# A change to a kernel

A Trainium2 kernel in raw Bass. Each change is traced through the code before it is run; then its result is given, and at the end why.

## The inputs

From the reference program:

~~~python
D_MODEL = 1024
BATCH = 1
SEQ = 256
DEPTH = 2
CTX_LEN = 256
GRID_W = 64
EPS = 1e-6
MLA_HEADS = 4
MLA_Q_RANK = 256
MLA_KV_RANK = 128
MLA_NOPE = 64
MLA_ROPE = 32
MLA_V = 64
ROPE_BASE = 10000.0
Q_BLOCK = 128
NA_HEADS = 4
NA_DIM = 64
NA_KR = 8
NA_KC = 16
ML_HEADS = 4
ML_QK = 64
ML_V = 128
ML_CHUNK = 128
N_EXPERTS = 16
D_EXPERT = 1024
EC_FACTOR = 2
MLA_W = MLA_HEADS * MLA_V
NA_W = NA_HEADS * NA_DIM
ML_W = ML_HEADS * ML_V
IN_SIZES = (MLA_Q_RANK, MLA_KV_RANK, MLA_ROPE,
            NA_W, NA_W, NA_W,
            ML_HEADS * ML_QK, ML_HEADS * ML_QK, ML_W, ML_W, 4 * ML_HEADS,
            3 * D_MODEL)
D_IN = sum(IN_SIZES)
kernel_name = 'hybrid_mla_natten_mlstm_ecmoe_diffusion'
_drawn_inputs = setup_inputs
def setup_inputs(seed: int = 0) -> dict:
    key = jax.random.key(seed)
    ks = iter(jax.random.split(key, 32))
    nrm = lambda shape, scale: jax.random.normal(next(ks), shape, jnp.float32) * scale
    L, D = DEPTH, D_MODEL
    f_bias = jnp.linspace(3.0, 6.0, ML_HEADS)
    gate_base = jnp.concatenate([jnp.zeros(ML_HEADS), f_bias, jnp.zeros(ML_HEADS), f_bias])
    return {
        'x': nrm((BATCH, SEQ, D), 1.0),
        'c': nrm((BATCH, D), 1.0),
        'ctx': nrm((BATCH, CTX_LEN, D), 1.0),
        'c_ctx': nrm((D,), 1.0),
        'w_mod': nrm((L, D, 6 * D), 0.5 * D ** -0.5),
        'b_mod': nrm((L, 6 * D), 0.02),
        'g_pre1': 1.0 + nrm((L, D), 0.02),
        'g_post1': 1.0 + nrm((L, D), 0.02),
        'g_pre2': 1.0 + nrm((L, D), 0.02),
        'g_post2': 1.0 + nrm((L, D), 0.02),
        'w_in': nrm((L, D, D_IN), D ** -0.5),
        'g_q': 1.0 + nrm((L, MLA_Q_RANK), 0.02),
        'g_kv': 1.0 + nrm((L, MLA_KV_RANK), 0.02),
        'w_uq': nrm((L, MLA_Q_RANK, MLA_HEADS, MLA_NOPE + MLA_ROPE), MLA_Q_RANK ** -0.5),
        'w_ukv': nrm((L, MLA_KV_RANK, MLA_HEADS, MLA_NOPE + MLA_V), MLA_KV_RANK ** -0.5),
        'rpb': nrm((L, NA_HEADS, 2 * NA_KR - 1, 2 * NA_KC - 1), 0.1),
        'b_ml_gates': gate_base + nrm((L, 4 * ML_HEADS), 0.1),
        'g_ml': 1.0 + nrm((L, ML_W), 0.02),
        'w_br_mla': nrm((L, MLA_W, D), MLA_W ** -0.5),
        'w_br_na': nrm((L, NA_W, D), NA_W ** -0.5),
        'w_br_ml': nrm((L, ML_W, D), ML_W ** -0.5),
        'w_out': nrm((L, D, D), D ** -0.5),
        'w_router': nrm((L, D, N_EXPERTS), D ** -0.5),
        'w_e1': nrm((L, N_EXPERTS, D, D_EXPERT), D ** -0.5),
        'w_e3': nrm((L, N_EXPERTS, D, D_EXPERT), D ** -0.5),
        'w_e2': nrm((L, N_EXPERTS, D_EXPERT, D), D_EXPERT ** -0.5),
    }
def setup_inputs(seed=0):
    import zlib
    import numpy as np
    out = dict(_drawn_inputs(seed))
    spreads = {}
    factors = {'g_post2': 3.091, 'g_q': 7.716, 'g_kv': 2.715, 'rpb': 5.281}
    for name, (base, spread) in spreads.items():
        noise = np.random.default_rng([zlib.crc32(name.encode()), seed]).standard_normal(out[name].shape)
        drawn = base * np.exp(spread * noise) if base else spread * noise
        out[name] = jnp.asarray(drawn.astype(out[name].dtype))
    for name, factor in factors.items():
        out[name] = (out[name] * factor).astype(out[name].dtype)
    return out
~~~

## The kernel

This version passes the check below. Parts that the changes do not touch are left out, as marked.

~~~python
from contextlib import ExitStack
import numpy as np
import concourse.bass as bass
from concourse import mybir
F32 = mybir.dt.float32
ALU = mybir.AluOpType
ACT = mybir.ActivationFunctionType
AX = mybir.AxisListType
P = 128
D = 1024
KD = D // P
CTX = 256
SEQ = 256
T = CTX + SEQ
EPS = 1e-6
NEG = -1e30
GRID_W = 64
HEADS = 4
Q_RANK = 256
NOPE = 64
ROPE = 32
QK = NOPE + ROPE
NA_KR, NA_KC = 8, 16
RPB_R, RPB_C = 2 * NA_KR - 1, 2 * NA_KC - 1
ML_V = 128
N_EXP = 16
CAP = 32
GROUP = P // CAP
SLOTS = 8
SLOT = 2048
BLK = SLOT // KD
# ... lines 32 to 34 left out
def rope_table():
# ... lines 36 to 41 left out
    sin = np.stack([-np.sin(ang), np.sin(ang)], 1).reshape(ROPE, SEQ)
    return np.stack([cos, sin], 1).astype(np.float32)
class Layer:
    def __init__(self, n):
# ... lines 46 to 49 left out
        self.tq = slice(self.t0, T)
        self.nt = len(self.chunks)
        self.ns = len(self.streams)
        self.units = [(kind, 2 * hp + i, t) for kind in ("mla", "na") for hp in range(HEADS // 2) for t in self.chunks
                      for i in range(2)]
        self.pairs = [(h, d) for h in range(HEADS) for d in range(2)]
        self.M = CAP * self.ns
        self.NT = P // self.M
        self.NW = D // self.NT
UNITS0, PAIRS0 = 32, 8
LAYER0 = dict(
    params_mg=16, params=64, wgp_ready=1, wuqr_ready=1, v_ones=1, rel_loaded=16 * 2 * HEADS, rel_mm=1, rel_turned=1, rel_ready=1,
# ... lines 62 to 68 stand in the diff
    x_post1=4, x_post2=4, logit_parts=4, lgT_ready=4, logits=4, logits_used=4, lg_shift=1, lg_exp=1, aff_ready=1, affT_tr=1, rank_ready=1, rank_tr=1,
    hot_ready=16, rows_scaled=16, weighted=4, gathered=16, gt_tr=4, gt_ready=4, xs_lat=8, xs_ctx=8, silu=N_EXP,
    hid_ready=N_EXP, hid_tr=N_EXP, hidT_ready=N_EXP, y_taken=N_EXP,
    scattered=32, ya_added=33,
)
def before(name, l):
    return LAYER0[name] * l
# ... lines 76 to 94 left out
            loads += [("mod", *MOD_GROUPS[o], k) for o, k in mods_first(layer, step)]
        if 1 <= jp < KD // 2 - 1:
            loads += [("branch", layer, jp + 1)]
    loads += [("out", layer, nb) for nb in range(D // BLK)]
    return loads
def ring_loads(layer):
# ... lines 101 to 107 stand in the diff
    turn = 0
    for name in 2 * PROJECTIONS:
        if name[:2] in ("nq", "nk", "nv"):
            b = 7
        elif name[:4] == "gate" and name[4] != "_":
# ... lines 113 to 120 left out
def pj_index(l, name):
    return l * len(PROJECTIONS) + PROJECTIONS.index(name)
# ... lines 123 to 166 left out
def backbone(nc, x, c, ctx, c_ctx, w_mod, b_mod, g_pre1, g_post1, g_pre2, g_post2, w_in, g_q, g_kv, w_uq, w_ukv,
             rpb, b_ml_gates, g_ml, w_br_mla, w_br_na, w_br_ml, w_out, w_router, w_e1, w_e3, w_e2, rope, out):
    with ExitStack() as stack:
# ... lines 170 to 172 left out
        def sem(name):
            if name not in sems:
                sems[name] = stack.enter_context(nc.semaphore(name))
            return sems[name]
# ... lines 177 to 192 left out
        wuq = sb("wuq", 2, HEADS, QK + ROPE)
# ... lines 194 to 198 left out
        vcol = sb("vcol", 32)
# ... lines 200 to 209 left out
        def view(at, *dims):
            n = int(np.prod(dims))
            assert at + n <= ARENA, (at, dims)
            v = arena[:, at:at + n]
            if len(dims) == 1:
                return v
            names = "abcde"[:len(dims)]
            return v.rearrange(f"p ({' '.join(names)}) -> p {' '.join(names)}",
                               **{k: d for k, d in zip(names, dims)})
        hT = view(0, KD, T)
        mT = view(4096, HEADS, T)
# ... lines 221 to 226 left out
        sgo = view(14352, HEADS, T)
        mv1 = view(10240, 4, HEADS, ML_V + 1)
        hml = view(12304, 4, HEADS, ML_V)
# ... lines 230 to 233 left out
        gcol = view(22544, 4, 64)
        enm = view(22800, 4, 64)
        xn1 = view(12304, 4, D)
        junk1 = view(19968, D)
        cq = view(10240, 2, T)
# ... lines 239 to 260 stand in the diff
        G1 = view(18432, 2, D)
        tmp1 = view(20480, D)
        junk_y = view(12288, D)
        hots, Srs, Sgs = ([view(19968 + 512 * b, 2, 2, P), view(19200 + 256 * b, 1, 2, P)] for b in range(3))
        mod4_acc = [view(at, 512) for at in (13312, 13824, 21504, 22912)]
        XTs = [view(8192, 4, KD, P), view(6144, 4, KD, P)]
        XSTs = [[view(8192 + 2048 * b, KD, GROUP, 64) for b in range(2)],
                [view(8192 + 1024 * b, KD, GROUP, 32) for b in range(2)]]
# ... lines 269 to 276 left out
        affT = view(22144, SEQ)
        lgT = view(22400, T)
        wk = [view(22400 + 256 * b, SEQ) for b in range(2)]
        GT = view(22400, 2, SEQ)
        msk = view(22912, SEQ)
        csum = view(23168, SEQ)
# ... lines 283 to 287 left out
        ps = stack.enter_context(nc.psum_tensor("ps", [P, 8, 512], F32))
        COL_C, COL_GQ, COL_GKV, COL_GML = 0, 16, 20, 22
# ... lines 290 to 302 left out
        used = sem("weights_used")
# ... lines 304 to 306 left out
        def _(sp):
            sp.dma_start(vrow[0:8, :], c.rearrange("a (k p) -> (a k) p", p=P)).then_inc(small, 16)
            sp.dma_start(vrow[8:16, :], c_ctx.rearrange("(k p) -> k p", p=P)).then_inc(small, 16)
            sp.dma_start(vrow[16:20, :], g_q.rearrange("l (k p) -> (l k) p", p=P)).then_inc(small, 16)
            sp.dma_start(vrow[20:22, :], g_kv).then_inc(small, 16)
            sp.dma_start(vrow[22:30, :], g_ml.rearrange("l (k p) -> (l k) p", p=P)).then_inc(small, 16)
            sp.dma_start(rope_t[64:96, :, :], rope).then_inc(small, 16)
            for s, src in ((1, x), (0, ctx)):
                sp.dma_start(X[:, 2 * s:2 * s + 2, :], src.rearrange("a (c p) d -> p (a c) d", p=P)).then_inc(sem("x_loaded"), 16)
            def spare_free(l, name):
                if name[:3] == "mix" and name[3:].isdigit():
                    sp.wait_ge(sem("mg_branch"), before("mg_branch", l) + 24)
                    if l == 0:
                        sp.wait_ge(sem("mod_part"), 2 * KD + 4 + int(name[3:]) + 1)
                elif name == "ctx_rows":
                    sp.wait_ge(sem("n1_xn"), before("n1_xn", l) + 4)
                elif name == "mixer_consts":
                    sp.wait_ge(sem("roped"), before("roped", l) + 1)
                    sp.wait_ge(sem("proj_ready"), pj_index(l, "v3") + 1)
                elif name == "old_rows":
# ... lines 327 to 333 stand in the diff
                    sp.wait_ge(sem("x_post1"), before("x_post1", l) + layers[l].nt)
                elif name == "yg":
                    sp.wait_ge(sem("n2_rstd"), before("n2_rstd", l) + layers[l].nt)
                    sp.wait_ge(sem("mod_summed"), 3)
                elif name == "xst1":
                    sp.wait_ge(sem("logit_parts"), before("logit_parts", l) + layers[l].nt)
                else:
                    sp.wait_ge(sem("wo_ready"), before("wo_ready", l) + 4 * layers[l].nt)
            def load(n, dst, src):
                if isinstance(SLOT_OF[n], str):
                    spare_free(0 if n < BASE[1] else 1, SLOT_OF[n])
                elif PREVIOUS[n] is not None:
                    sp.wait_ge(used, PREVIOUS[n] + 1)
                sp.dma_start(dst, src).then_inc(landed(n), 16)
            for l in range(2):
                n_ring, n_expert = BASE[l], BASE[l] + len(ring_loads(l))
                for (kind, lw, *a), j in issue_order(l):
                    if kind == "mod4":
                        sp.wait_ge(sem("mg_branch"), 24)
                        if a[0] >= 4:
                            sp.wait_ge(sem("mod_part"), 2 * KD + a[0] - 3)
# ... lines 355 to 359 left out
                    if kind == "branch":
                        jp = a[0]
                        if jp < 2:
                            sp.wait_ge(sem("attn_score"), before("attn_score", l) + len(layers[l].units) // 2 + 1)
                        else:
                            sp.wait_ge(sem("mg_branch"), before("mg_branch", l) + 6 * (jp - 1))
                        cols = slice(jp * BLK, (jp + 1) * BLK)
                        for k0, w in ((0, w_br_mla), (2, w_br_na), (4, w_br_ml)):
                            k1 = k0 + w.shape[1] // P
# ... lines 369 to 384 left out
            for s in range(2):
                sp.wait_ge(sem("x_post2"), before("x_post2", 1) + s + 1)
                sp.dma_start(out[0, s * P:(s + 1) * P, :], X[:, 2 + s, :]).then_inc(sem("out_stored"), 16)
            sp.wait_ge(sem("out_stored"), 32)
        @block.gpsimd
        def _(pool):
# ... lines 391 to 400 left out
            def params_mla(l):
                for k in range(2):
                    pool.dma_start(wuq[:, k, :, 0:QK], w_uq[l, k * P:(k + 1) * P, :, :]).then_inc(sem("params"), 16)
# ... lines 404 to 426 left out
            def mod_rows_wait():
                pool.wait_ge(sem("mod_rows_loaded"), rows_loaded[0])
                pool.nop().then_inc(sem("mod_rows_ready"), 1)
# ... lines 430 to 468 left out
            pool.nop().then_inc(sem("consts_ready"), 1)
# ... lines 470 to 476 left out
            def gates_weights(l):
# ... lines 478 to 481 left out
                for d in range(2):
                    for f in range(2):
                        at = (2 * d + f) * HEADS
                        own(pool.tensor_copy(gate_sum[:, f, d, 0:HEADS], sum4[:, at:at + HEADS]))
                pool.nop().then_inc(sem("wgp_ready"), 1)
            def rope_weights(l):
# ... lines 488 to 492 left out
                pool.nop().then_inc(sem("wuqr_ready"), 1)
# ... lines 494 to 497 left out
            def rel_bias(l):
                pool.wait_ge(sem("sc_ready"), before("sc_ready", l) + HEADS)
                for r in range(2):
                    for h in range(HEADS):
                        at = ((l * HEADS + h) * RPB_R + NA_KR - 1 - 2 - r) * RPB_C + NA_KC - GRID_W
                        src = bass.AP(rpb.tensor, at, [[1, GRID_W], [RPB_C, 6], [1, GRID_W]])
                        pool.dma_start(BT[64 * r:64 * r + 64, h, :, :], src).then_inc(sem("rel_loaded"), 16)
                pool.wait_ge(sem("rel_turned"), before("rel_turned", l) + 1)
                half = NA_KC // 2
# ... lines 507 to 513 left out
                pool.nop().then_inc(sem("rel_ready"), 1)
            mod_rows_wait()
            for l in range(2):
                for f in range(2):
                    for d in range(2):
                        p0 = 64 * f + 32 * d
                        at = (2 * d + f) * HEADS
# ... lines 521 to 531 left out
            def router_weights(l):
                pool.wait_ge(sem("router_loaded"), 64 * (l + 1))
                pool.wait_ge(sem("mod_col"), 6 if l else 3)
                pool.wait_ge(sem("proj_ready"), pj_index(l, "q3") + 1)
# ... lines 536 to 542 left out
                pool.nop().then_inc(sem("router_scaled"), 1)
            for l, L in enumerate(layers):
# ... lines 545 to 552 left out
                for g in range(GROUPS):
# ... lines 554 to 562 left out
                    pool.nop().then_inc(sem("weighted"), 1)
                    if g == 0:
                        pool.wait_ge(used, expert_load(l, 1, 1, 3) + 1 if l == 0 else expert_load(l, 0, 2, 3) + 1)
# ... lines 566 to 572 left out
        def _(pe):
            taken = [0]
            def next_slot():
                n = taken[0]
                taken[0] += 1
                pe.wait_ge(landed(n), 16 * USE[n])
                return w_slot(n)
            def transpose(o, i, n):
                return pe.transpose(o, i, ident[0:n, 0:n])
            def mod_product(o, k):
# ... lines 583 to 586 left out
                mm.then_inc(used, 1)
# ... lines 588 to 647 left out
            slot_done = [False]
            def project(l, name, o, pairs, release=False):
                i = pj_index(l, name)
                assert i == pj[0]
                pj[0] += 1
                if BANK_USED_BY[i] is not None:
                    pe.wait_ge(sem("proj_taken"), BANK_USED_BY[i] + 1)
                for k, (a, b) in enumerate(pairs):
                    mm = pe.matmul(o(ps[:, PROJECTION_BANK[i], :]), a, b, start=k == 0, stop=k == len(pairs) - 1)
                    if k == 0 and slot_done[0]:
                        mm.then_inc(used, 1)
                        slot_done[0] = False
                mm.then_inc(sem("proj_ready"), 1)
                slot_done[0] |= release
            def blk(w, n=BLK):
                return w[:, 0:KD * n].rearrange("p (k n) -> p k n", k=KD)
            def feature_major(l, name, w, j, tok, release):
                project(l, name, lambda b: b[:, tok],
                        [(w[:, k, j * P:(j + 1) * P], hT[:, k, tok]) for k in range(KD)], release)
# ... lines 667 to 669 left out
            for l, L in enumerate(layers):
                tq = L.tq
# ... lines 672 to 689 left out
                def parts_of(name, stationary, ready):
# ... lines 691 to 693 left out
                    if BANK_USED_BY[i] is not None:
                        pe.wait_ge(sem("proj_taken"), BANK_USED_BY[i] + 1)
# ... lines 696 to 706 left out
                pe.wait_ge(sem("proj_taken"), pj_index(l, "gate_parts") + 1)
# ... lines 708 to 724 left out
                pe.wait_ge(sem("proj_taken"), pj[0])
# ... lines 726 to 776 left out
                slot_done[0] = True
                w_cq = blk(next_slot())
                for j in range(2):
                    feature_major(l, f"cq{j}", w_cq, j, tq, j == 1)
                i = pj_index(l, "kr")
                assert i == pj[0]
                pj[0] += 1
                pe.wait_ge(sem("proj_taken"), pj_index(l, "kr_parts") + 1)
                pe.wait_ge(sem("proj_taken"), BANK_USED_BY[i] + 1)
                pe.matmul(ps[64:96, PROJECTION_BANK[i], :], sum4[:, :], kr_parts, start=True, stop=True).then_inc(used, 1)
                slot_done[0] = False
                pe.matmul(ps[96:128, PROJECTION_BANK[i], 0:SEQ], sum4_turned[:, :], kr_parts[:, CTX:T], start=True, stop=True)\
                    .then_inc(sem("proj_ready"), 1)
                pe.wait_ge(sem("proj_taken"), pj_index(l, "ckv") + 1)
                project(l, "ckv_sum", lambda b: b[:, :], [(ones[:, :], sq[:, 2, :])])
                pe.wait_ge(sem("proj_taken"), pj_index(l, "cq1") + 1)
                project(l, "cq_sum", lambda b: b[:, tq], [(ones[:, :], sq[:, k, tq]) for k in range(2)])
                pe.wait_ge(sem("rel_loaded"), before("rel_loaded", l) + 2 * HEADS * 16)
                pe.wait_ge(sem("num_used"), before("num_used", l) + len(L.pairs) * L.nt // 2)
                bt = BT.rearrange("p h d c -> p (h d c)")
# ... lines 797 to 829 stand in the diff
                def score(i):
                    kind, h, t = L.units[i]
                    nkey = T if t >= 2 else CTX
                    if i >= 2:
                        pe.wait_ge(sem("attn_exp"), before("attn_exp", l) + i - 1)
                    p0 = 64 * (h % 2)
                    if kind == "mla":
                        a, b = qT[0:QK, h, t * P:(t + 1) * P], kT[0:QK, h, 0:nkey]
# ... lines 838 to 840 left out
                def turn(i):
# ... lines 842 to 846 left out
                    for j in range(nk_):
                        mm = transpose(ps[:, 2 + i % 2, j * P:(j + 1) * P], Pa[i % 2][:, j * P:(j + 1) * P], P)
                    mm.then_inc(sem("attn_tr"), 1)
                def values(i):
# ... lines 851 to 856 left out
                    for j in range(nk_):
                        for b in range(2):
                            mm = pe.matmul(ps[64 * b:64 * b + 64, 4 + i // 2 % 2, 0:P], v[:, j, (h + b) * 64:(h + b + 1) * 64],
                                           PT[b][:, j * P:(j + 1) * P], start=j == 0, stop=j == nk_ - 1)
                    mm.then_inc(sem("attn_v"), 1)
                def gate_products(n0, n1):
                    for n in range(n0, n1):
                        f, k = divmod(n, KD)
                        g = pj_index(l, f"gate{f}")
                        if n % (2 * KD) == 0:
                            gate_w[0] = blk(next_slot())
                        if k == 0:
                            assert g == pj[0]
                            pj[0] += 1
                            if BANK_USED_BY[g] is not None:
                                pe.wait_ge(sem("proj_taken"), BANK_USED_BY[g] + 1)
                        mm = pe.matmul(ps[:, PROJECTION_BANK[g], tq], gate_w[0][:, k, (f % 2) * P:(f % 2 + 1) * P], hT[:, k, tq],
                                       start=k == 0, stop=k == KD - 1, skip_group_check=True)
                        if k == KD - 1:
                            mm.then_inc(sem("proj_ready"), 1)
                        if n and n % (2 * KD) == 0:
                            mm.then_inc(used, 1)
                gate_w = [None]
                nu = len(L.units)
                pe.wait_ge(sem("rel_turned"), before("rel_turned", l) + 1)
                for i in range(nu + 2):
                    if i < nu:
                        score(i)
                    if i < nu:
                        gate_products(6 * KD * i // nu, 6 * KD * (i + 1) // nu)
                    if 1 <= i <= nu:
# ... lines 888 to 891 left out
                pe.wait_ge(sem("proj_taken"), pj[0])
                pe.nop().then_inc(used, 1)
                u = 0
                for jp in range(KD // 2):
                    wb = branches[jp % 2]
                    pe.wait_ge(sem(f"branch_landed_{jp % 2}"), 48 * (2 * l + jp // 2 + 1))
                    for m in range(3):
                        if jp:
                            wg = blk(next_slot())
                        for half in range(2):
# ... lines 902 to 909 left out
                            k0, src = ((0, aT["mla"]), (2, aT["na"]), (4, mT))[m]
                            nk_ = 4 if m == 2 else 2
                            freed = 0
                            for k in range(nk_):
# ... lines 914 to 917 left out
                                if freed and k == nk_ - 2:
                                    mm.then_inc(used, freed)
                            mm.then_inc(sem("mg_branch"), 1)
# ... lines 921 to 933 left out
                pe.wait_ge(sem("merged"), before("merged", l) + KD)
                wo = [blk(next_slot()) for nb in range(D // BLK)]
                o = 0
                for t in L.chunks:
                    for nb in range(D // BLK):
                        if o >= 6:
                            pe.wait_ge(sem("wo_taken"), before("wo_taken", l) + o - 5)
                        for k in range(KD):
                            mm = pe.matmul(ps[:, o % 6, 0:BLK], merged[:, k, t * P:(t + 1) * P], wo[nb][:, k, :],
                                           start=k == 0, stop=k == KD - 1)
                            if k == 0 and t == L.chunks[-1] and nb:
                                mm.then_inc(used, 1)
# ... lines 946 to 953 left out
                pe.nop().then_inc(used, 1)
# ... lines 955 to 981 left out
                def logit_sums(j):
                    t = L.chunks[j]
                    at = (t % 2 * L.ns + L.streams.index(t // 2)) * N_EXP
# ... lines 985 to 1041 left out
                def scatter(g):
# ... lines 1043 to 1045 left out
                    for o in range(NB_):
                        si, c2, half = o // 4, (o // 2) % 2, o % 2
# ... lines 1048 to 1051 left out
                def expert_in(e, m):
                    for q in range(4):
# ... lines 1054 to 1069 left out
                        mm.then_inc(used, 1)
# ... lines 1071 to 1075 left out
                def expert_out(e):
# ... lines 1077 to 1079 left out
                    for q in range(4):
# ... lines 1081 to 1087 left out
                        mm.then_inc(used, 1)
                gather(0)
                for e in range(N_EXP + 1):
# ... lines 1091 to 1094 left out
                    g, at = divmod(e, GROUP)
# ... lines 1096 to 1116 left out
        def _(act):
# ... lines 1118 to 1127 left out
            def exp_ln():
                act.preload_act_table_set("natural_log_exp_and_others")
# ... lines 1130 to 1137 left out
            def norm_ctx(l, which, dst):
                n = f"n{which}"
                sc, sh = ((SC1, SH1), (SC2, SH2))[which - 1]
                for k in range(KD):
                    act.wait_ge(sem(f"{n}_tr"), before(f"{n}_tr", l) + k + 1)
                    act.activation(dst[:, k, 0:CTX], ps[:, k % 2, 0:CTX], ACT.Identity, bias=mod_col(l, sh, k, 0),
                                   scale=mod_col(l, sc, k, 0)).then_inc(sem(f"{n}_ctx"), 1)
            pj = [0]
            def bank(l, name):
                i = pj_index(l, name)
                assert i == pj[0]
                pj[0] += 1
                act.wait_ge(sem("proj_ready"), i + 1)
                return ps[:, PROJECTION_BANK[i], :]
            def took(ins):
                ins.then_inc(sem("proj_taken"), 1)
            def took_plain(o, i, func=ACT.Copy, scale=1.0):
                took(act.activation(o, i, func, scale=scale))
# ... lines 1156 to 1164 left out
            for l, L in enumerate(layers):
                tq, nt = L.tq, L.nt
# ... lines 1167 to 1172 left out
                if l == 0:
                    for k in range(KD):
                        act.wait_ge(sem("n1_tr"), k + 1)
                        copy(hT[:, k, 0:CTX], ps[:, k % 2, 0:CTX]).then_inc(sem("raw_ctx"), 1)
# ... lines 1177 to 1225 left out
                for t in L.chunks:
                    for h in range(HEADS):
# ... lines 1228 to 1232 left out
                b = bank(l, "ckv")
                copy(ckv, b)
                took(act.activation(sq[:, 2, :], b, ACT.Square))
                took_plain(kr_parts, bank(l, "kr_parts"))
                for c2 in range(2):
                    b = bank(l, f"cq{c2}")
                    copy(cq[:, c2, tq], b[:, tq])
                    took(act.activation(sq[:, c2, tq], b[:, tq], ACT.Square))
                b = bank(l, "kr")
                copy(kT[64:96, :, 0:CTX], b[64:96, 0:CTX].rearrange("p (a t) -> p a t", a=1).to_broadcast([32, HEADS, CTX]))
                copy(kr_a, b[64:96, CTX:T])
                took(copy(kr_b, b[96:128, 0:SEQ]))
                for j, (name, n_) in ((1, ("ckv_sum", P)), (0, ("cq_sum", Q_RANK))):
                    b = bank(l, name)
# ... lines 1247 to 1267 stand in the diff
                    if i >= 2:
                        act.wait_ge(sem("attn_v"), before("attn_v", l) + i // 2)
                    copy(PT[i % 2][:, 0:n_], ps[:, 2 + i % 2, 0:n_]).then_inc(sem("attn_pt"), 1)
                nu = len(L.units)
                for i in range(nu + 1):
                    if i < nu:
                        n_ = T if L.units[i][2] >= 2 else CTX
# ... lines 1275 to 1277 left out
                        act.activation(Pa[i % 2][:, 0:n_], ps[:, i % 2, 0:n_], ACT.Exp, bias=stat[:, 32 + i % 2:33 + i % 2],
# ... lines 1279 to 1281 left out
                    for f in range(6):
                        if i < nu and gate_step(f, nu) == i:
                            took_plain(early[f][:, tq], bank(l, f"gate{f}")[:, tq])
                act.wait_ge(sem("attn_o"), before("attn_o", l) + nu // 2)
                act.wait_ge(sem("proj_taken"), pj[0])
                for u in range(24):
# ... lines 1288 to 1292 left out
                    act.activation(sg_m[u % 3][:, tq], src[:, tq], ACT.Sigmoid).then_inc(sem("mg_sig"), 1)
# ... lines 1294 to 1296 left out
                def gate_rows_taken(which, G):
                    for si, s in enumerate(L.streams):
                        for half in range(2):
                            act.wait_ge(sem(f"g{which}_ready"), before(f"g{which}_ready", l) + 2 * si + half + 1)
                            copy(G[:, s, 512 * half:512 * half + 512], ps[:, gate_bank(which, 2 * si + half), :]).then_inc(sem(f"g{which}_taken"), 1)
# ... lines 1302 to 1370 left out
                for e in range(N_EXP + 1):
                    if e < N_EXP:
                        act.wait_ge(used, expert_load(l, e, 0, 3) + 1)
# ... lines 1374 to 1379 left out
                    g, at = divmod(e, GROUP)
# ... lines 1381 to 1397 left out
        def _(dve):
# ... lines 1399 to 1403 left out
            def mod_row(o):
# ... lines 1405 to 1408 left out
                else:
                    dve.wait_ge(used, mod_loaded(o))
                dve.wait_ge(sem("mod_rows_ready"), o + 1)
                own(dve.tensor_tensor(dst, ps[:, 6, :], b_row[:, :], ALU.add))
                dve.scalar_tensor_tensor(out=dst, in0=dst, scalar=one_add[:, g:g + 1], in1=g_row[:, :],
                                         op0=ALU.add, op1=ALU.mult).then_inc(sem("mod_row"), 1)
# ... lines 1415 to 1442 left out
            def norm_rows(l, which, j, t, dst):
# ... lines 1444 to 1448 left out
                dve.tensor_scalar(a, b, stat[:, t:t + 1], None, ALU.mult).then_inc(sem(f"{n}_xn"), 1)
            def norm_lat(l, which, hdst):
                n = f"n{which}"
                sc, sh = ((SC1, SH1), (SC2, SH2))[which - 1]
                for k in range(KD):
                    dve.wait_ge(sem(f"{n}_tr"), before(f"{n}_tr", l) + k + 1)
                    dve.tensor_scalar(hdst[:, k, CTX:T], ps[:, 2 + k % 2, 0:SEQ], mod_col(l, sc, k, 1), mod_col(l, sh, k, 1),
                                      ALU.mult, ALU.add).then_inc(sem(f"{n}_lat"), 1)
            dve.wait_ge(sem("consts_ready"), 1)
            for l, L in enumerate(layers):
                tq, nt = L.tq, L.nt
                for t in range(4):
                    norm_rows(l, 1, t, t, xn1)
                if l == 0:
                    for k in range(KD):
                        dve.wait_ge(sem("n1_tr"), k + 1)
                        dve.tensor_copy(hT[:, k, CTX:T], ps[:, 2 + k % 2, 0:SEQ]).then_inc(sem("raw_lat"), 1)
# ... lines 1466 to 1475 left out
                dve.wait_ge(sem("proj_taken"), pj_index(l, "gate_rows") + 1)
                fg = slice(64, 128)
                dve.scalar_tensor_tensor(out=rA[fg, :], in0=rF[fg, :], scalar=-1.0, in1=rF[fg, :],
                                         op0=ALU.mult, op1=ALU.max).then_inc(sem("abs_f"), 1)
# ... lines 1480 to 1559 left out
                dve.tensor_tensor(hv, hv, rb, ALU.mult).then_inc(sem("hn_ready"), 1)
                dve.wait_ge(small, 16 * 6)
                cos, sin = rope_t[64:96, 0, :], rope_t[64:96, 1, :]
                dve.wait_ge(sem("proj_taken"), pj_index(l, "kr") + 1)
                own(dve.tensor_tensor(kr_a, kr_a, cos, ALU.mult))
                own(dve.tensor_tensor(kr_b, kr_b, sin, ALU.mult))
                def heads(a):
                    return a.rearrange("p (a t) -> p a t", a=1).to_broadcast([32, HEADS, SEQ])
                dve.tensor_tensor(kT[64:96, :, CTX:T], heads(kr_a), heads(kr_b), ALU.add)
                dve.wait_ge(sem("proj_taken"), pj_index(l, "cq_sum") + 1)
                for c2 in range(2):
                    at = COL_GQ + 2 * l + c2
                    dve.scalar_tensor_tensor(out=cq[:, c2, tq], in0=cq[:, c2, tq], scalar=vcol[:, at:at + 1],
                                             in1=rs2[0][:, tq], op0=ALU.mult, op1=ALU.mult)
                dve.scalar_tensor_tensor(out=ckv, in0=ckv, scalar=vcol[:, COL_GKV + l:COL_GKV + l + 1],
                                         in1=rs2[1], op0=ALU.mult, op1=ALU.mult).then_inc(sem("lowrank_ready"), 1)
# ... lines 1576 to 1593 stand in the diff
                    dve.wait_ge(sem("attn_score"), before("attn_score", l) + i + 1)
                    if kind == "na" and t >= 2:
                        d0 = 2 - 2 * (t - 2)
                        loc = ps[:, i % 2, CTX:T]
                        dve.wait_ge(sem("rel_ready"), before("rel_ready", l) + 1)
                        own(dve.tensor_tensor(loc, loc, BT[:, h, d0:d0 + 4, :].rearrange("p d c -> p (d c)"), ALU.add))
                    dve.tensor_reduce(stat[:, 32 + i % 2:33 + i % 2], ps[:, i % 2, 0:n_], AX.X, ALU.max, negate=True)\
                        .then_inc(sem("attn_max"), 1)
                def normalise(i):
                    n_ = T if L.units[i][2] >= 2 else CTX
                    dve.wait_ge(sem("attn_exp"), before("attn_exp", l) + i + 1)
                    own(dve.reciprocal(stat[:, 36 + i % 2:37 + i % 2], stat[:, 34 + i % 2:35 + i % 2]))
                    dve.tensor_scalar(Pa[i % 2][:, 0:n_], Pa[i % 2][:, 0:n_], stat[:, 36 + i % 2:37 + i % 2], None, ALU.mult)\
# ... lines 1607 to 1620 left out
                for u in range(24):
                    jp, m, half = u // 6, (u // 2) % 3, u % 2
                    dst = merged[:, 2 * jp + half, tq]
                    dve.wait_ge(sem("mg_sig"), before("mg_sig", l) + u + 1)
                    dve.wait_ge(sem("mg_branch"), before("mg_branch", l) + u + 1)
                    if m == 0:
                        dve.tensor_tensor(dst, sg_m[u % 3][:, tq], ps[:, 3 + u % 3, tq], ALU.mult).then_inc(sem("mg_used"), 1)
                    else:
# ... lines 1629 to 1632 left out
                        if m == 2:
                            ins.then_inc(sem("merged"), 1)
                            dve.wait_ge(sem("merged"), before("merged", l) + 2 * jp + half + 1)
# ... lines 1636 to 1659 left out
                def logits_of(j):
# ... lines 1661 to 1665 left out
                    dve.scalar_tensor_tensor(out=lg[:, a, :], in0=ps[:, 3 + 4 * (j % 2), a * N_EXP:(a + 1) * N_EXP],
                                             scalar=stat[:, t:t + 1], in1=shl[:, si, :],
                                             op0=ALU.mult, op1=ALU.add).then_inc(sem("logits_used"), 1)
# ... lines 1669 to 1693 left out
                dve.tensor_tensor(af, lgs, per_token(60), ALU.mult).then_inc(sem("aff_ready"), 1)
# ... lines 1695 to 1709 left out
                def one_hot(g):
# ... lines 1711 to 1713 left out
                    for si in range(ns):
                        for c2 in range(2):
                            at = si * N_EXP + GROUP * g
# ... lines 1717 to 1733 left out
                def scatter_add(g):
                    for o in range(NB_):
                        si, c2, half = o // 4, (o // 2) % 2, o % 2
# ... lines 1737 to 1740 left out
                for e in range(N_EXP + 1):
                    g, at = divmod(e, GROUP)
# ... lines 1743 to 1748 left out
                    if e < N_EXP:
                        dve.wait_ge(sem("silu"), before("silu", l) + e + 1)
                        dve.wait_ge(used, expert_load(l, e, 1, 3) + 1)
                        dve.tensor_tensor(hids[l][:, 0:NW], sghs[l][:, 0:NW], ps[:, 1, 0:NW], ALU.mult)\
                            .then_inc(sem("hid_ready"), 1)
                    if e:
                        ee = (e - 1) % GROUP
                        dve.wait_ge(used, expert_load(l, e - 1, 2, 3) + 1)
                        for j in range(4):
                            si, at = y_piece(L, j)
# ... lines 1759 to 1811 left out
~~~

## The check

Each version is built for the chip and then run in the instruction-level simulator with its race detector on. The run must end, and the outputs must be finite and agree with the reference within bounds. A version can fail by a data race, a semaphore race, a deadlock, NaN or inf, wrong values, a read of memory that it has not written, or a refusal by the build. The simulator fills memory that was never written with NaN and refuses most reads of bytes that still belong to an earlier tile. The race detector takes semaphore waits and drains, with what follows from them, as order. Queue order serves between TensorE's matmuls and transposes, except in the row-tile case below; on another engine it does not order a compute instruction's write after an earlier compute instruction's read, whatever the distance. It also counts as data races, when nothing orders them, two engines on one PSUM bank and 32-partition quadrant, reads included; two matmuls from different row tiles of one tiling mode into one bank and quadrant; and two Pool instructions in which different Q7 cores both read or both write the same 16 partitions, the cores being counted from each operand's start partition. A wait on an engine's compute instruction covers its earlier compute instructions. Most reads of SBUF or PSUM bytes last written under another tensor's name are refused, padding included.

## Change 1, to the kernel above

~~~diff
--- before.py
+++ after.py
@@ -62,7 +62,7 @@
     n1_rstd=4, n1_xn=4, n1_tr=KD, n1_lat=KD, n1_ctx=KD, n2_rstd=4, router_scaled=1, shift_ready=1, xt_lo=4, xt_hi=4, xt_act=4, xt_dve=4,
     abs_f=1, log1p=1, rows_ready=1, rows_tr=1, cols_ready=1, sc_ready=HEADS, nm_ready=PAIRS0, e1_ready=4 * PAIRS0,
     exp_done=4 * PAIRS0, p_ready=PAIRS0, num_ready=2 * PAIRS0, num_used=2 * PAIRS0, head_rstd=1, hn_ready=1,
-    hm_tr=HEADS, mlstm_out=HEADS, lowrank_ready=1, roped=1,
+    hm_tr=HEADS, mlstm_out=HEADS, hm_taken=HEADS, lowrank_ready=1, roped=1,
     attn_score=UNITS0, attn_max=UNITS0, attn_exp=UNITS0, attn_p=UNITS0, attn_tr=UNITS0, attn_pt=UNITS0,
     attn_v=UNITS0 // 2, attn_o=UNITS0 // 2, mg_gate=18, mg_sig=24, mg_branch=24, mg_used=24, merged=KD,
     wo_ready=16, wo_taken=16, g1_ready=4, g1_taken=4, g2_ready=4, g2_taken=4, post1_rstd=4, post2_rstd=4,
@@ -101,7 +101,7 @@
     return [w for w in weight_loads(layer) if w[0] != "branch"]
 PROJECTIONS = ["gate_parts", "mq0", "gate_rows", "mq1", "mk0", "mk1", *(f"mv{h}{t}" for h in range(2) for t in range(4)),
       "nq0", "nq1", "nk0", "nk1", *(f"nv{t}" for t in range(4)), "ckv", "kr_parts", "cq0", "cq1", "kr", "ckv_sum", "cq_sum",
-      *(f"mo{h}" for h in range(HEADS)), "k0", "k1", *(f"v{t}" for t in range(4)), *(f"q{h}" for h in range(HEADS)),
+      "mo0", "mo1", *(f"q{h}" for h in range(HEADS)), "k0", "k1", *(f"v{t}" for t in range(4)), "mo2", "mo3",
       *(f"gate{f}" for f in range(6))]
 PROJECTION_BANK, BANK_USED_BY = [], []
 def _assign_banks():
@@ -239,22 +239,22 @@
         ckv = view(11264, T)
         sq = view(21520, 3, T)
         rs2 = [view(11776, T), view(23056, T)]
-        qT = view(14352, HEADS, T)
+        qT = view(12304, HEADS, T)
         kT = view(16400, HEADS, T)
-        vM = view(21520, 4, HEADS * 64)
+        vM = view(22544, 4, HEADS * 64)
         krt = view(9728, 2, SEQ)
         kr_a, kr_b = (krt[64:96, b, :] for b in range(2))
-        qrt = view(12800, HEADS, SEQ)
+        qrt = view(21520, HEADS, SEQ)
         nq = view(18448, 2, T)
         nk = view(19472, 2, T)
         nv = view(20496, 4, HEADS * 64)
-        early = [view(at, T) for at in (10240, 10752, 11264, 13824, 22544, 23056)]
+        early = [view(at, T) for at in (10240, 10752, 11264, 11776, 21520, 22032)]
         BT = view(8192, HEADS, 6, GRID_W)
-        Pa = [view(11776 + 512 * b, T) for b in range(2)]
-        PT = [view(12800 + 512 * b, T) for b in range(2)]
-        branches = [view(14336 + SLOT * b, SLOT).rearrange("p (k n) -> p k n", k=KD) for b in range(2)]
+        Pa = [view(14352 + 512 * b, T) for b in range(2)]
+        PT = [view(15376 + 512 * b, T) for b in range(2)]
+        branches = [view(12304 + 4096 * b, SLOT).rearrange("p (k n) -> p k n", k=KD) for b in range(2)]
         merged = view(8192, KD, T)
-        sg_m = [view(12288 + 512 * b, T) for b in range(3)]
+        sg_m = [view(14352 + 512 * b, T) for b in range(3)]
         tmp_m = view(20480, T)
         mod_acc = [view(20992, SLOT), view(18432, SLOT)]
         Ym = view(14336, 4, D)
@@ -327,7 +327,7 @@
                     sp.wait_ge(sem("mod_tr"), 6)
                 elif name == "ya0":
                     if l:
-                        sp.wait_ge(sem("mg_branch"), before("mg_branch", l) + 18)
+                        sp.wait_ge(sem("merged"), before("merged", l) + KD)
                     else:
                         sp.wait_ge(sem("x_post1"), 2)
                 elif name in ("ya1", "gains"):
@@ -797,33 +797,34 @@
                 for b in range(3):
                     mm = pe.matmul(ps[:, 4 + b, :], flip[:, :], bt[:, 512 * b:512 * b + 512], start=True, stop=True)
                 mm.then_inc(sem("rel_mm"), 1)
-                for half in range(2):
-                    w = blk(next_slot())
-                    for j in range(2):
-                        feature_major(l, f"mo{2 * half + j}", w, j, tq, j == 1)
+                pe.wait_ge(sem("hn_ready"), before("hn_ready", l) + 1)
+                pe.wait_ge(sem("rel_turned"), before("rel_turned", l) + 1)
                 def turn_heads(hs):
                     for h in hs:
                         if h >= 2:
-                            pe.wait_ge(sem("mlstm_out"), before("mlstm_out", l) + h - 1)
+                            pe.wait_ge(sem("hm_taken"), before("hm_taken", l) + h - 1)
                         for t in L.chunks:
                             mm = transpose(ps[:, 4 + h % 2, t * P:(t + 1) * P], hml[:, t, h, :], P)
-                            if slot_done[0]:
-                                mm.then_inc(used, 1)
-                                slot_done[0] = False
                         mm.then_inc(sem("hm_tr"), 1)
-                pe.wait_ge(sem("hn_ready"), before("hn_ready", l) + 1)
-                pe.wait_ge(sem("rel_turned"), before("rel_turned", l) + 1)
                 turn_heads((0, 1))
+                w = blk(next_slot())
+                for j in range(2):
+                    feature_major(l, f"mo{j}", w, j, tq, j == 1)
+                    if j == 0:
+                        turn_heads((2, 3))
                 pe.wait_ge(sem("lowrank_ready"), before("lowrank_ready", l) + 1)
+                pe.wait_ge(sem("wuqr_ready"), before("wuqr_ready", l) + 1)
+                pe.nop().then_inc(used, 1)
+                slot_done[0] = False
+                for h in range(HEADS):
+                    project(l, f"q{h}", lambda b: b[:, tq], [(wuq[:, k, h, :], cq[:, k, tq]) for k in range(2)])
                 for hp in range(HEADS // 2):
                     project(l, f"k{hp}", lambda b: b[:, :], [(wukv[:, 0, hp * P:(hp + 1) * P], ckv[:, :])])
                 for t in range(4):
                     project(l, f"v{t}", lambda b: b[:, 0:256], [(ckv[:, t * P:(t + 1) * P], wukv[:, 1, :])])
-                turn_heads((2, 3))
-                pe.wait_ge(sem("wuqr_ready"), before("wuqr_ready", l) + 1)
-                for h in range(HEADS):
-                    project(l, f"q{h}", lambda b: b[:, tq], [(wuq[:, k, h, :], cq[:, k, tq]) for k in range(2)])
-                pe.wait_ge(sem("mlstm_out"), before("mlstm_out", l) + HEADS)
+                w = blk(next_slot())
+                for j in range(2):
+                    feature_major(l, f"mo{2 + j}", w, j, tq, j == 1)
                 pe.wait_ge(sem("proj_taken"), pj[0])
                 pe.wait_ge(sem("roped"), before("roped", l) + 1)
                 pe.wait_ge(sem("rel_turned"), before("rel_turned", l) + 1)
@@ -1247,21 +1248,24 @@
                     cols = tq if j == 0 else slice(0, T)
                     own(act.activation(rs2[j][:, cols], b[:, cols], ACT.Ln, bias=eps_t[:, 0:1], scale=1.0 / n_))
                     took(act.activation(rs2[j][:, cols], rs2[j][:, cols], ACT.Exp, scale=-0.5))
+                for h in range(2):
+                    took_plain(sgo[:, h, tq], bank(l, f"mo{h}")[:, tq], ACT.Sigmoid)
+                scale = float(np.float32(QK) ** np.float32(-0.5))
+                act.wait_ge(sem("hm_tr"), before("hm_tr", l) + HEADS)
                 for h in range(HEADS):
-                    took_plain(sgo[:, h, tq], bank(l, f"mo{h}")[:, tq], ACT.Sigmoid)
-                exp_ln()
+                    b = bank(l, f"q{h}")
+                    act.activation(qT[0:QK, h, tq], b[0:QK, tq], ACT.Copy, scale=scale)
+                    took_plain(qrt[64:96, h, :], b[QK:P, CTX:T], scale=scale)
                 for hp in range(HEADS // 2):
                     b = bank(l, f"k{hp}")
                     copy(kT[0:64, 2 * hp, :], b[0:64, :])
                     took_plain(kT[0:64, 2 * hp + 1, :], b[64:128, :])
                 for t in range(4):
                     took_plain(vM[:, t, :], bank(l, f"v{t}")[:, 0:256])
-                scale = float(np.float32(QK) ** np.float32(-0.5))
+                for h in range(2, HEADS):
+                    took_plain(sgo[:, h, tq], bank(l, f"mo{h}")[:, tq], ACT.Sigmoid)
+                exp_ln()
                 act.wait_ge(sem("mlstm_out"), before("mlstm_out", l) + HEADS)
-                for h in range(HEADS):
-                    b = bank(l, f"q{h}")
-                    act.activation(qT[0:QK, h, tq], b[0:QK, tq], ACT.Copy, scale=scale)
-                    took_plain(qrt[64:96, h, :], b[QK:P, CTX:T], scale=scale)
                 def pt_copy(i):
                     n_ = T if L.units[i][2] >= 2 else CTX
                     act.wait_ge(sem("attn_tr"), before("attn_tr", l) + i + 1)
@@ -1576,18 +1580,20 @@
                 dve.wait_ge(sem("rel_mm"), before("rel_mm", l) + 1)
                 dve.tensor_copy(BT.rearrange("p h d c -> p (h d c)").rearrange("p (b n) -> p b n", b=3), ps[:, 4:7, :])\
                     .then_inc(sem("rel_turned"), 1)
-                dve.wait_ge(sem("proj_taken"), pj_index(l, "mo3") + 1)
                 for h in range(HEADS):
                     dve.wait_ge(sem("hm_tr"), before("hm_tr", l) + h + 1)
                     at = COL_GML + 4 * l + h
-                    dve.scalar_tensor_tensor(out=mT[:, h, tq], in0=ps[:, 4 + h % 2, tq], scalar=vcol[:, at:at + 1],
-                                             in1=sgo[:, h, tq], op0=ALU.mult, op1=ALU.mult)\
-                        .then_inc(sem("mlstm_out"), 1)
+                    dve.tensor_scalar(mT[:, h, tq], ps[:, 4 + h % 2, tq], vcol[:, at:at + 1], None, ALU.mult)\
+                        .then_inc(sem("hm_taken"), 1)
                 dve.wait_ge(sem("proj_taken"), pj_index(l, "q3") + 1)
                 ql = qT[64:96, :, CTX:T]
                 own(dve.tensor_tensor(ql, ql, heads(cos), ALU.mult))
                 own(dve.tensor_tensor(qrt[64:96, :, :], qrt[64:96, :, :], heads(sin), ALU.mult))
                 dve.tensor_tensor(ql, ql, qrt[64:96, :, :], ALU.add).then_inc(sem("roped"), 1)
+                dve.wait_ge(sem("hm_taken"), before("hm_taken", l) + HEADS)
+                for h in range(HEADS):
+                    dve.wait_ge(sem("proj_taken"), pj_index(l, f"mo{h}") + 1)
+                    dve.tensor_tensor(mT[:, h, tq], mT[:, h, tq], sgo[:, h, tq], ALU.mult).then_inc(sem("mlstm_out"), 1)
                 def row_max(i):
                     kind, h, t = L.units[i]
                     n_ = T if t >= 2 else CTX
~~~

### Trace

1. The diff, hunk by hunk.
- LAYER0: adds `hm_taken=HEADS`.
- PROJECTIONS: order becomes mo0, mo1, q0-3, k0, k1, v0-3, mo2, mo3, gates. Banks follow from the list.
- Views: qT to 12304, vM to 22544, qrt to 21520. `early` becomes 10240, 10752, 11264, 11776, 21520, 22032. Pa goes to 14352, PT to 15376, branches to 12304 and 16400, sg_m to 14352.
- SP: `ya0` in layer 1 waits on `merged`, not `mg_branch`.
- PE: head transposes move around mo0. Then come a nop on `used`, q, k, v, then mo2 and mo3.
- ACT: follows the new order, with a wait on `hm_tr` before the qT writes.
- DVE: mT is written without sgo (`hm_taken`), then multiplied by sgo (`mlstm_out`) after `roped`.

2. qT 12304..14352 is exactly hml (4·4·128 = 2048). Can ACT overwrite a head not yet transposed? `act.wait_ge(sem("hm_tr"), ... + HEADS)` stands before the first qT write, and hm_tr reaches 4 on the last transpose of head 3. That closes it.

3. qrt 21520..22544 covers sq[0] and sq[1]. PE read these for cq_sum, and ACT reaches the qrt write only after `bank(l, "cq_sum")` waited for that matmul. vM 22544..23568 covers sq[2] and rs2[1]. PE read sq[2] for ckv_sum, and DVE reads rs2[1] for `lowrank_ready`. PE waits for lowrank_ready before q, so proj_ready of v0 implies it. Both are ordered.

4. Pa and PT at 14352..16400 cover sgo. DVE reads all of sgo before `roped`'s successors `mlstm_out` 1..4. ACT waits for mlstm_out + HEADS before the attention loop, so its Pa and PT writes are ordered.

5. Is there a cycle in the head transposes? turn_heads((0, 1)) gives hm_tr 1 and 2. DVE copies and raises hm_taken to 1 and 2. Head 2 waits for hm_taken 1 and head 3 for 2, with no dependence on sgo. DVE then waits for q3 taken. ACT needs hm_tr 4 and mo0/mo1, which PE has issued. The final mT multiply needs mo3 taken, and PE issues mo3 without waiting for `roped` first. No cycle here.

6. branches[0] 12304..14352 is qT, and branches[1] 16400..18448 is kT. The load for jp < 2 waits for attn_score at units//2 + 1, the first "na" score, so every mla score has read them. `early[3]` at 11776 lies under merged[7], written for jp = 3 after mg_sig ≥ 20, while early is read at u < 6. sg_m under Ym: the Ym matmuls wait for all of `merged`. Ordered.

7. branches[1] now ends at 18448, and mod_acc[1] starts at 18432, a 16-element overlap that the old 18432 end avoided. The lines that write mod_acc are left out, so this stays a possible race and no more.

8. Now the ring releases on `used`. Every slot that PE takes must give one increment. In the old code:
- cq: release at cq1, paid by the kr matmul `.then_inc(used, 1)`, `slot_done` False.
- mo0/mo1: release at mo1, paid by mo2's first matmul.
- mo2/mo3: release at mo3, paid by the first transpose in turn_heads: `if slot_done[0]: mm.then_inc(used, 1)`.
- gates: n = 16 and n = 32 pay for the first two, and `pe.nop().then_inc(used, 1)` after the loop pays for the third.
That balances.

9. The new code:
- cq is paid as before.
- The mo0/mo1 slot is paid by the new `pe.nop().then_inc(used, 1)`, then `slot_done[0] = False`.
- q0..v3 have release False, so the flag stays False. mo2's first matmul pays nothing, correctly.
- mo3 has `j == 1` release, so `slot_done[0]` becomes True.
Who pays it? The turn_heads payment was removed. What follows is three waits and then `def score`. gate_products does not test the flag. Its increments at n = 16, n = 32 and the closing nop belong to the three gate slots, as in step 8. The omitted parts of score, turn and values ran with the flag False in the passing code, so a payment there would have been dead. The next printed consumer is `project` in layer 1.

10. Effect: from layer 0's attention on, `used` is one short of the number of released slots. Ring loads waiting for `PREVIOUS[n] + 1` go one release later, which eight slots may absorb. Exact waits do not absorb it. DVE does `dve.wait_ge(used, expert_load(l, e, 1, 3) + 1)` before hid_ready. With e = 0 the release of that load brings `used` only to expert_load(0, 0, 1, 3). Some later release might make it up if PE runs ahead.

11. The last trip settles it. For e = 16, DVE waits for `expert_load(0, 15, 2, 3) + 1`, the last slot of layer 0. PE's last release in expert_out(15) leaves `used` one below. No further slot exists until layer 1. PE reaches layer 1 only after the last scatter, which needs the y pieces this DVE wait guards. The extra increment in layer 1's first `project` sits behind that chain, so the engines wait on each other for ever.

12. The new nop itself: before it PE waits for lowrank_ready and wuqr_ready, neither of which follows mo1's matmuls. On the chip a nop's increment may fire while a matmul is in flight, as the Trainium skill's PSUM page says of sequencer instructions. The slot of mo0/mo1 could then be reloaded early. The check counts a wait on an engine's compute instruction as covering earlier ones, and a nop is not one, so whether it reports this depends on what else orders the reload.

13. router_weights waits for q3 proj_ready, which no longer implies k and v. Its destination lines are left out, so nothing follows from it.

14. Weighing: steps 7, 12 and 13 are possible races resting on unseen lines or on treatment of a nop. The lost release of the mo2/mo3 slot holds on every schedule and follows from printed lines. The run is expected to stop in layer 0's expert phase, waiting on `used`.

Verdict before the run: it deadlocks (chance of passing: 5 in 100).

### Result

The version deadlocked.

~~~text
DeadlockException: Deadlock detected!
simulate(): machine quiescent with 7 timeline(s) still parked — deadlock:
  Core 0: PE waits for DVE, DVE waits for PE.
  Core 0: PE is stuck at I-2513 (EventSemaphore, just before kernel.py:917): mod_part (Sem119) is 0 and must be >= 1. DVE I-9661 (TensorScalarPtr, kernel.py:1432) would add 1, but comes 6 instructions after I-9652, where DVE is stuck; 23 more instructions would add to it.
  Core 0: DVE is stuck at I-9652 (EventSemaphore, just before kernel.py:1416): weights_used (Sem100) is 29 and must be >= 30. PE I-2514 (Matmult, kernel.py:917) would add 2, but comes 1 instruction after I-2513, where PE is stuck; 431 more instructions would add to it.
  Core 0: SP is stuck at I-135 (DMACopy, kernel.py:347): weights_used (Sem100) is 29 and must be >= 30. PE I-2514 (Matmult, kernel.py:917) would add 2, but comes 1 instruction after I-2513, where PE is stuck; 431 more instructions would add to it.
  Core 0: PL is stuck at I-1222 (DMACopy, kernel.py:417): mod_row (Sem152) is 1 and must be >= 2. DVE I-9655 (TensorScalarPtr, kernel.py:1417) would add 1, but comes 2 instructions after I-9652, where DVE is stuck; 4 more instructions would add to it.
  Core 0: ACT is stuck at I-8048 (Activation, kernel.py:1297): mg_gate (Sem193) is 2 and must be >= 3. PE I-2531 (Matmult, kernel.py:908) would add 1, but comes 16 instructions after I-2513, where PE is stuck; 33 more instructions would add to it.
~~~

## Trying a fix

Step 9 found it: nothing pays for the mo2/mo3 slot. DVE's `weights_used` 29 against 30, also SP's shortfall, is that increment, met before step 11's place. PE then lacks DVE's `mod_part`. Pay after `proj_taken` covers mo3, clearing `slot_done[0]`.

~~~diff
--- before.py
+++ after.py
@@ -240,5 +240,5 @@
         sq = view(21520, 3, T)
         rs2 = [view(11776, T), view(23056, T)]
-        qT = view(12304, HEADS, T)
+        qT = view(12288, HEADS, T)
         kT = view(16400, HEADS, T)
         vM = view(22544, 4, HEADS * 64)
@@ -251,9 +251,9 @@
         early = [view(at, T) for at in (10240, 10752, 11264, 11776, 21520, 22032)]
         BT = view(8192, HEADS, 6, GRID_W)
-        Pa = [view(14352 + 512 * b, T) for b in range(2)]
-        PT = [view(15376 + 512 * b, T) for b in range(2)]
-        branches = [view(12304 + 4096 * b, SLOT).rearrange("p (k n) -> p k n", k=KD) for b in range(2)]
+        Pa = [view(14336 + 512 * b, T) for b in range(2)]
+        PT = [view(15360 + 512 * b, T) for b in range(2)]
+        branches = [view(12288 + 4096 * b, SLOT).rearrange("p (k n) -> p k n", k=KD) for b in range(2)]
         merged = view(8192, KD, T)
-        sg_m = [view(14352 + 512 * b, T) for b in range(3)]
+        sg_m = [view(14336 + 512 * b, T) for b in range(3)]
         tmp_m = view(20480, T)
         mod_acc = [view(20992, SLOT), view(18432, SLOT)]
@@ -533,5 +533,5 @@
                 pool.wait_ge(sem("router_loaded"), 64 * (l + 1))
                 pool.wait_ge(sem("mod_col"), 6 if l else 3)
-                pool.wait_ge(sem("proj_ready"), pj_index(l, "q3") + 1)
+                pool.wait_ge(sem("proj_ready"), pj_index(l, "mo3") + 1)
                 for s in layers[l].streams:
                     for kh in range(2):
@@ -815,6 +815,4 @@
                 pe.wait_ge(sem("lowrank_ready"), before("lowrank_ready", l) + 1)
                 pe.wait_ge(sem("wuqr_ready"), before("wuqr_ready", l) + 1)
-                pe.nop().then_inc(used, 1)
-                slot_done[0] = False
                 for h in range(HEADS):
                     project(l, f"q{h}", lambda b: b[:, tq], [(wuq[:, k, h, :], cq[:, k, tq]) for k in range(2)])
@@ -827,4 +825,6 @@
                     feature_major(l, f"mo{2 + j}", w, j, tq, j == 1)
                 pe.wait_ge(sem("proj_taken"), pj[0])
+                pe.nop().then_inc(used, 1)
+                slot_done[0] = False
                 pe.wait_ge(sem("roped"), before("roped", l) + 1)
                 pe.wait_ge(sem("rel_turned"), before("rel_turned", l) + 1)
~~~

The count reaches 30 before the gates, and q0's first matmul pays for mo0/mo1 in place of step 12's nop. Step 7's likely overlap goes: moving `qT`, `Pa`, `PT`, `branches` and `sg_m` down 16 ends `branches[1]` at 18432; `qT` then covers the tail of `mv1`, read before `hn_ready`. Waiting for mo3 restores what q3 implied in `router_weights`. The remaining risk is a race on an unseen view or wait that the deadlock hid. Chance of passing: 73 in 100.

The patched version passed the check.

The run confirms that the missing release caused the deadlock; the patched version was not run on a chip. The patch cures it and keeps the new order. "The count reaches 30 before the gates" is false: the 29 already held three gate increments, so 30 comes later. The view shifts and the later `router_weights` wait guess at left-out lines and are unproven singly; that wait may come later than it has to. The n = 0 gate matmul could pay instead.

## Why change 1 failed

The rule comes from the code: each slot taken owes one increment of `used`, and a deferred one needs a later instruction that pays it, either by testing the flag or outright, and that is not itself held up by a wait that counts on it. Before the change, the first head transpose after mo3 tested it. The nop of the patch is sound because PE has waited until ACT took mo3's bank, so the slot's last read is over. A chip would hang as well.

The trace in hindsight. The forecast was right. Step 9 decided it, by asking who pays for mo3's release.

Step 14 is false in "expected to stop in layer 0's expert phase": the run stopped in the merge phase. Step 11's chain was therefore never reached, and it was not the last trip that settled the run. The exact wait that it met is the printed `dve.wait_ge(used, mod_loaded(o))` in `mod_row`, which steps 10 and 11 passed over. SP's ring load is one release short too, but PE, whose next matmul would supply it, waits for DVE's `mod_part`, so it is DVE's wait that closes the cycle.

Steps 7 and 13 rested on left-out lines. The 16-column overlap of step 7 is gone from the patched version, where `branches[1]` ends at 18432. So is the nop of step 12, where q0's first matmul now pays, and `router_weights` waits for mo3. None of these hazards was reported in the failing run, which deadlocked, and the pass does not settle whether any was real.

To carry over. When projections that share a deferred weight-slot release are reordered, list every slot taken and find the instruction that pays its `used` increment, above all for the last one before a loop that does not test the flag. Then look for the first exact wait on that count, which may come well before the last one.
